# A change to a kernel

A Trainium2 kernel in raw Bass. Each change is traced through the code before it is run; then its result is given, and at the end why.

## The inputs

From the reference program:

~~~python
D_MODEL = 1024
BATCH = 1
SEQ = 512
DEPTH = 2
N_MIXERS = 2
N_A = (DEPTH + 1) // 2
N_B = DEPTH // 2
EPS = 1e-6
M_HEADS = 8
M_DV = D_MODEL // M_HEADS
M_DK = M_DV // 2
M_CHUNK = 128
GATE_CAP = 15.0
A_IN = 2 * M_HEADS * M_DK + 2 * D_MODEL + 2 * M_HEADS
G_CHUNK = 128
G_FFN = 4 * D_MODEL
G_HALF = G_FFN // 2
G_GROUP = 128
G_GROUPS = G_HALF // G_GROUP
FFN_HIDDEN = 4 * D_MODEL
DEPTH_2 = 1
Q_BLOCK = 128
H_A = 8
QK_NOPE = 128
QK_ROPE = 64
V_DIM = 128
Q_LORA = 256
KV_LORA = 128
ROPE_THETA = 10000.0
H_B = 16
KV_B = 4
GROUP = H_B // KV_B
HD_B = 64
WINDOW = 128
NUM_BUCKETS = 32
MAX_DISTANCE = 128
D_FF = 2816
CONV_W = 3
W_IN_SIZES = (Q_LORA, KV_LORA + QK_ROPE, H_B * HD_B, KV_B * HD_B, KV_B * HD_B, D_MODEL, D_MODEL)
W_IN_COLS = sum(W_IN_SIZES)
W_IN_SPLITS = tuple(int(s) for s in np.cumsum(W_IN_SIZES)[:-1])
_drawn_inputs = setup_inputs
def setup_inputs(seed=0):
    out = dict(first_inputs(seed))
    for name, value in second_inputs(seed + 1).items():
        if name != "x":
            out[name + "_2"] = value
    return out
def setup_inputs(seed=0):
    import zlib
    import numpy as np
    out = dict(_drawn_inputs(seed))
    spreads = {}
    factors = {'b_b_in': 7.853,
     'b_ln_g': 3.307,
     'b_ln_b': 8.0,
     'norm1_g_2': 5.248,
     'q_a_norm_g_2': 8.0,
     'kv_a_norm_g_2': 8.0,
     'sinks_2': 8.0,
     'conv_b_2': 19.99,
     'norm2_g_2': 7.882}
    for name, (base, spread) in spreads.items():
        noise = np.random.default_rng([zlib.crc32(name.encode()), seed]).standard_normal(out[name].shape)
        drawn = base * np.exp(spread * noise) if base else spread * noise
        out[name] = __import__('jax').numpy.asarray(drawn.astype(out[name].dtype))
    for name, factor in factors.items():
        out[name] = (out[name] * factor).astype(out[name].dtype)
    return out
~~~

## The kernel

This version passes the check below. Parts that the changes do not touch are left out, as marked.

~~~python
import math
from contextlib import ExitStack
import numpy as np
import concourse.bass as bass
from concourse import mybir
F32 = mybir.dt.float32
F32R = mybir.dt.float32r
I32 = mybir.dt.int32
ALU = mybir.AluOpType
ACT = mybir.ActivationFunctionType
AX = mybir.AxisListType.X
P = 128
S = 512
D = 1024
KB = D // P
NC = S // P
EPS = 1e-6
HID = 4 * D
HEADS = 8
# ... lines 20 to 23 left out
QL, KVL, ROPE = 256, 128, 64
WH, WKV, WD, SPAN = 16, 4, 64, 384
W_IN2 = QL + KVL + ROPE + WH * WD + 2 * WKV * WD + 2 * D
DFF = 2816
FB = DFF // P
TILE = 2048
# ... lines 30 to 34 left out
COL, at = {}, 0
for rows in ROWS:
    for name, n in rows:
        COL.setdefault(name, at)
# ... lines 39 to 45 stand in the diff
for name, tiles, blocks in PHASES:
    T0[name], N0[name] = t, n
    t, n = t + tiles, n + tiles * blocks
TOTAL_Q = n // 4
NORMS = [("x0", 8), ("q_lat", 2), ("kv_lat", 1), ("fin", 1)]
NI = {name: i for i, (name, _) in enumerate(NORMS)}
SQ0 = {name: sum(k for _, k in NORMS[:i]) for i, (name, _) in enumerate(NORMS)}
BOUNDS = {"a_out": 0, "ffn0": 1, "b_out": 2, "ffn1": 3, "out2": 4}
G0 = {"ffn0": 0, "ffn1": HID // P}
GHI0 = {"ffn0": 4, "ffn1": HID // P + 8}
PAIRS = {name: 4 * i for i, name in enumerate(["a_out last", "ffn0 first", "ffn0 last", "b_out last", "ffn1 first",
                                               "ffn1 last", "in2 first", "out2 last"])}
NEXT = {"a_out": "ffn0", "ffn0": "b_in", "b_out": "ffn1", "ffn1": "in2", "out2": "conv"}
HALF = S // 2
ADA_HEAD = 8
# ... lines 61 to 66 stand in the diff
PI_IN = float(np.nextafter(np.float32(math.pi), np.float32(0)))
def program(nc, A, out):
    ctx = ExitStack()
    with ctx:
# ... lines 71 to 75 left out
        region.at = base
# ... lines 77 to 80 left out
        def at(name, reg, shape, dt=F32, off=0):
            return nc.alloc_sbuf_tensor_at(name, shape, dt, offset=place[reg] + off)
# ... lines 83 to 90 left out
        def sem(name):
            if name not in sems:
                sems[name] = ctx.enter_context(nc.semaphore(name))
            return sems[name]
        X = at("x_res", "X", [P, KB, S])
        h_hi = at("h_hi", "H", [P, KB, S], F32R)
        h_lo = at("h_lo", "H", [P, KB, S], F32R, 16384)
        g_hi = at("g_hi", "G", [P, KB, S], F32R)
        g_lo = at("g_lo", "G", [P, KB, S], F32R, 16384)
        Y = at("y_acc", "Y", [P, KB, S])
        raw = [at(f"raw{i}", "RAW", [P, TILE], F32, i * 8192) for i in range(2)]
        w_hi = [at(f"w_hi{i}", "WHI", [P, TILE], F32R, i * 8192) for i in range(2)]
        w_lo = [at(f"w_lo{i}", "WLO", [P, TILE], F32R, i * 8192) for i in range(2)]
        ada_raw = at("ada_raw", "AD", [P, KB, 256])
        T = [at(f"tmp{i}", "T", [P, S], F32, i * 2048) for i in range(4)]
# ... lines 106 to 117 left out
        V = sm("vcols", [P, NCOL])
# ... lines 119 to 127 left out
        bank = [ctx.enter_context(nc.psum_tensor(f"bank{i}", [P, S], F32)) for i in range(8)]
# ... lines 129 to 182 left out
        qb = at("qb", "G", [P, KB, S])
        kb = at("kb", "G", [P, 2, S], F32, 16384)
        vb = at("vb", "G", [P, NC, 256], F32, 20480)
        qlat = at("qlat", "G", [P, 2, S], F32, 24576)
        ckv = at("ckv", "G", [P, 1, S], F32, 28672)
        krope = at("krope", "G", [P, 1, S], F32, 30720)
        qlat_lo = at("qlat_lo", "G", [P, 2, S], F32R, 24576)
        ckv_lo = at("ckv_lo", "G", [P, 1, S], F32R, 28672)
        qlat_hi = at("qlat_hi", "T", [P, 2, S], F32R)
# ... lines 192 to 200 stand in the diff
        sin = at("sin", "C", [P, S], F32, 2048)
        rt = [at(f"rope_tmp{i}", "S2", [P, S], F32, i * 2048) for i in range(2)]
        pos_i = at("pos_i", "Y", [P, S], I32)
# ... lines 204 to 208 left out
        w_bias = [at(f"w_bias{i}", "AD", [P, SPAN], F32, i * 2048) for i in range(2)]
        pt = rt + [at(f"probs_t{i}", "C", [P, S], F32, i * 2048) for i in range(2)]
        wa_p = at("wa_p", "Y", [P, 8, S])
# ... lines 212 to 214 left out
        def by_part(ap):
            x = ap[:, 0:1536].rearrange("p (k h d) -> p k h d", k=2, h=4)
            return x[:, :, :, 0:P], x[:, :, :, P:P + ROPE]
        def parts(ap):
            x = ap[:, 0:1536].rearrange("p (k n) -> p k n", k=2)
            return (x[:, :, 0:4 * P].rearrange("p k (h d) -> p k h d", h=4),
                    x[:, :, 4 * P:768].rearrange("p k (h d) -> p k h d", h=4))
        def r3(slot, kc=KB):
            return raw[slot][:, 0:kc * 256].rearrange("p (k n) -> p k n", k=kc)
        def cols(w, c0, n):
            return w.rearrange("(k p) n -> p k n", p=P)[:, :, bass.ds(c0, n)]
# ... lines 226 to 228 left out
        def f32(ap):
            return ap.bitcast(F32)
        @block.sync
        def _(sp):
            sp.dma_start(cst[:], A["cst"]).then_inc(sem("cst_in"), 16)
# ... lines 234 to 245 left out
            for a in range(ADA_HEAD):
                sp.dma_start(ada_head[a][:], cols(A["ada_w"][0], a * 256, 256)).then_inc(sem(f"ada_head{a // 2}"), 16)
            def tile_in(slot, dst, src, t):
                if t is not None:
                    sp.wait_ge(sem("split_done"), t - 1)
                sp.dma_start(dst, src).then_inc(sem(f"tile_in{slot}"), 16)
# ... lines 252 to 259 left out
            for i in range(2):
                sp.dma_start(gw_raw[:, :, 32 * i:32 * i + 8], cols(w, A_IN - 16 + 8 * i, 8)).then_inc(sem("gates_in"), 16)
# ... lines 262 to 264 left out
            def n_tiles(w, t0, n, c0=0):
                def body(i):
                    for s in range(2):
                        tile_in(s, r3(s), cols(w, (2 * i + s) * 256 + c0, 256), t0 + 2 * i + s)
                loop(sp, n // 2, body)
# ... lines 270 to 280 left out
            sp.dma_start(relb[:], A["rel_bias_2"]).then_inc(sem("t5_in"), 16)
            sp.dma_start(onehot[:], A["onehot"]).then_inc(sem("t5_in"), 16)
            sp.dma_start(bandm[:], A["bandm"]).then_inc(sem("t5_in"), 16)
# ... lines 284 to 286 left out
            sp.dma_start(bin_bc[:], row_bc(A["b_b_in"][:, 2 * D:4 * D])).then_inc(sem("bin_in"), 16)
# ... lines 288 to 291 left out
            sp.dma_start(lng_bc[:], row_bc(A["b_ln_g"])).then_inc(sem("sgu_in"), 16)
            sp.dma_start(lnb_bc[:], row_bc(A["b_ln_b"])).then_inc(sem("sgu_in"), 16)
            sp.dma_start(ws_raw[:], A["b_ws"][0].rearrange("g t s -> t g s")).then_inc(sem("sgu_in"), 16)
            n_tiles(A["b_w_in"][0], T0["b_in"] + 8, 8)
            sp.wait_ge(sem("ln_scaled"), NC)
            sp.dma_start(bs_bc[:].rearrange("p g t -> p (g t)"), row_bc(A["b_bs"])).then_inc(sem("bs_in"), 16)
            w2 = A["b_w_out"][0].rearrange("(g r) n -> r g n", r=D)
            for g in range(2):
                for j in range(4):
                    tile_in(j % 2, r3(j % 2), cols(w2[:, g, :], j * 256, 256), T0["b_out"] + 4 * g + j)
            ffn(1, T0["ffn1"])
            w, t0 = A["w_in_2"][0], T0["in2"]
            tile_in(0, r3(0), cols(w, 0, 256), t0)
            tile_in(1, r3(1)[:, :, 0:192], cols(w, QL, 192), t0 + 1)
            for half in range(2):
# ... lines 307 to 332 stand in the diff
                def ups(i, b0=b0, t0=t0):
                    for s in range(2):
                        tile_in(s, r3(s), cols(A["w_up_2"][0], 256 * i + b0 * P + s * DFF, 256), t0 + 2 * i + s)
                loop(sp, nb // 2, ups)
                t0 += nb
                for j in range(4):
                    src = down[:, b0:b0 + nb, j * 256:j * 256 + 256]
# ... lines 340 to 347 left out
        def _(pe):
            def evacuated(bk, q):
                pe.wait_ge(sem(f"evac{bk}"), q + 1)
            def tile(t, s, q, hi, lo, kc=KB, tok=False, ready=None):
                pe.wait_ge(sem("split_done"), t + 1)
                wh = w_hi[s][:, 0:kc * 256].rearrange("p (k n) -> p k n", k=kc)
                wl = w_lo[s][:, 0:kc * 256].rearrange("p (k n) -> p k n", k=kc)
                for b in range(2):
                    evacuated(2 * s + b, q)
                    for half in range(2 if tok else 1):
                        for k in range(kc):
                            if b == 0 and half == 0:
                                for which, n in ready or []:
                                    pe.wait_ge(which, n + k + 1)
                            if tok:
                                c = 2 * b + half
                                ab = [(hi[:, k, c * P:c * P + P], wh[:, k]), (hi[:, k, c * P:c * P + P], wl[:, k]),
                                      (lo[:, k, c * P:c * P + P], wh[:, k])]
                                o = bank[2 * s + b][:, half * 256:half * 256 + 256]
                            else:
                                bs = slice(b * P, b * P + P)
                                ab = [(wh[:, k, bs], hi[:, k]), (wh[:, k, bs], lo[:, k]), (wl[:, k, bs], hi[:, k])]
                                o = bank[2 * s + b][:]
                            for j, (x, y) in enumerate(ab):
                                mm = pe.matmul(o, x, y, start=(k == 0 and j == 0), stop=(k == kc - 1 and j == 2))
                    mm.then_inc(sem("block_done"), 1)
# ... lines 374 to 421 left out
            def pair(t, q, hi, lo, ready=None, between=None, within=None):
                for half in range(2):
                    hs = slice(half * HALF, half * HALF + HALF)
                    for m in range(4):
                        s, b = m // 2, m % 2
                        if half == 0:
                            pe.wait_ge(sem("split_done"), t + s + 1)
                            evacuated(m, q)
                        wh, wl = (w[s][:, 0:KB * 256].rearrange("p (k n) -> p k n", k=KB) for w in (w_hi, w_lo))
# ... lines 431 to 440 left out
                        mm.then_inc(sem("block_done" if half else "half_done"), 1)
# ... lines 442 to 602 left out
            for i in range(6):
                for s in range(2):
                    tile(2 * i + s, s, i, h_hi, h_lo, tok=i in (2, 3), ready=[(sem("h_ready"), 0)] if i == s == 0 else None)
# ... lines 606 to 614 left out
            pe.matmul(bank[6][0:WH, :], relb[:], onehot[:], start=True, stop=True).then_inc(sem("t5_mm"), 1)
# ... lines 616 to 641 left out
            for half in range(2):
                for s in range(2):
                    m = 2 * s + half
                    if half == 0:
                        pe.wait_ge(sem("split_done"), t0 + s + 1)
                    evacuated(m, q0)
                    wh, wl = (w[s][:].rearrange("p (k n) -> p k n", k=KB) for w in (w_hi, w_lo))
# ... lines 649 to 661 left out
                    mm.then_inc(sem("block_done"), 1)
# ... lines 663 to 684 left out
            t0, q0 = T0["b_out"], N0["b_out"] // 4
            for i in range(6):
                first = i < 4
                tile(t0 + i, i % 2, q0 + i // 2, h_hi if first else g_hi, h_lo if first else g_lo,
                     ready=[(sem("sgu_split"), 0 if first else 8)] if i in (0, 4) else None)
            boundary("b_out", t0 + 6, q0 + 3, g_hi, g_lo)
# ... lines 691 to 712 stand in the diff
                pe.wait_ge(sem("split_done"), t + 1)
                pe.wait_ge(sem("lat_split"), ready)
                for triples, kc in jobs:
                    evacuated(n % 4, n // 4)
                    for k in range(kc):
                        for j, (x, y) in enumerate(triples(k)):
                            mm = pe.matmul(bank[n % 4][:], x, y, start=(k == 0 and j == 0),
                                           stop=(k == kc - 1 and j == 2))
                    mm.then_inc(sem("block_done"), 1)
                    n += 1
            for i in range(2):
                wh, wl = (w[i][:, 0:1536].rearrange("p (k n) -> p k n", k=2) for w in (w_hi, w_lo))
# ... lines 725 to 727 left out
            for i in range(2):
                wh, wl = (w[i][:, 0:1024].rearrange("p (h d) -> p h d", h=4) for w in (w_hi, w_lo))
# ... lines 730 to 760 left out
            def la_pv(u):
                h, c = u // NC, u % NC
                pe.wait_ge(sem("att_pt"), u + 1)
                if c == 0 and h >= 2:
                    pe.wait_ge(sem("la_o"), h - 1)
# ... lines 766 to 769 left out
            units = HEADS * NC
            for u in range(units + LA_LAG + 2):
                if u < units:
# ... lines 773 to 775 left out
                if LA_LAG <= u < units + LA_LAG:
                    turn(0, u - LA_LAG, T[(u - LA_LAG) % 4], NC)
            def wa_span(c):
# ... lines 779 to 792 stand in the diff
                pe.wait_ge(sem("att_pt"), WA0 + u + 1)
                if c == 0 and h >= 4 and h % 2 == 0:
                    pe.wait_ge(sem("wa_o"), h // 2 - 1)
                r0 = 64 * (h % 2)
                kv, ks = h // 4, wa_span(c)
                for i, k in enumerate(ks):
# ... lines 799 to 804 stand in the diff
            for u in range(units + WA_LAG + 2):
                if u < units:
# ... lines 807 to 815 stand in the diff
            boundary("out2", t0 + 2, q0 + 1, h_hi, h_lo)
            def result_turn(b):
                o = bank[4 + b % 4 if b < 7 else 4]
# ... lines 819 to 825 left out
            for b0, nb in CONV:
                def ups(i, t0=t0, q0=q0, b0=b0):
                    for s in range(2):
                        tile(t0 + 2 * i + s, s, q0 + i, h_hi, h_lo, ready=h_halves("out2") if s == 0 and b0 == 0 else None)
                loop(pe, nb // 2, ups)
                t0, q0 = t0 + nb, q0 + nb // 2
                for j in range(4):
# ... lines 833 to 835 left out
                    tile(t0 + j, j % 2, q0 + j // 2, g_hi, g_lo, kc=nb, ready=[(sem("conv_g"), b0 + 2)] if j == 0 else None)
# ... lines 837 to 843 left out
        def _(act):
            def done(s, b, q):
                act.wait_ge(sem("block_done"), 4 * q + 2 * s + b + 1)
            def w_split(u, s, n):
                act.wait_ge(sem(f"tile_in{s}"), 16 * (u + 2))
                act.wait_ge(sem("block_done"), n)
                act.activation(w_hi[s][:], raw[s][:], ACT.Copy).then_inc(sem("hi_done"), 1)
            def step_end(u, s, q):
                w_split(u, s, 4 * q + 2 * s + 2)
            def ada_in(a, layer, piece):
                act.wait_ge(sem("ada_summed"), a)
                act.dma_start(ada_raw[:], cols(A["ada_w"][layer], piece * 256, 256)).then_inc(sem("ada_in"), 16)
# ... lines 856 to 868 left out
            def boundary(name, u, q, y, shift):
# ... lines 870 to 872 left out
                def rs_out(half, n):
                    act.wait_ge(sem(f"rs_ready{half}"), n + 1)
                    act.activation(rs_sb[:, hs[half]], bank[4 * half][:, 0:HALF], ACT.Copy).then_inc(sem(f"rs_out{half}"), 1)
# ... lines 876 to 921 left out
            for b in range(KB):
                act.wait_ge(sem("x_turned"), b + 1)
                act.activation(X[:, b], bank[b % 4][:], ACT.Copy).then_inc(sem("x_copied"), 1)
# ... lines 925 to 930 left out
            for s in range(2):
                act.wait_ge(sem(f"tile_in{s}"), 16)
                act.activation(w_hi[s][:], raw[s][:], ACT.Copy).then_inc(sem("hi_done"), 1)
            ada_in(ADA_HEAD, 0, ADA_HEAD)
            h_split(0)
            def a_in(i, kind, i0):
                for s in range(2):
                    q = i + i0
                    for b in range(2):
# ... lines 940 to 952 left out
                        x.then_inc(sem(f"evac{2 * s + b}"), 1)
# ... lines 954 to 956 left out
            def gate_step(t):
                if t == 0:
                    act.wait_ge(sem("gates_in"), 64)
                    act.activation(gw_hi[:], gw_raw[:], ACT.Copy).then_inc(sem("gw_hi"), 1)
                if 4 <= t < 8:
                    act.wait_ge(sem("k_turned"), t - 3)
                    act.activation(k_tok[:, t - 4], bank[6][:], ACT.Copy).then_inc(sem("k_tok"), 1)
# ... lines 964 to 988 left out
            for c in range(-1, NC):
# ... lines 990 to 995 left out
                for hg in range(2 if c >= 0 else 0):
                    act.wait_ge(sem("m_gated"), 2 * c + hg + 1)
                    act.activation(h_hi[:, hg:8:2, c * P:c * P + P],
                                   T[2 + hg][:].rearrange("p (h t) -> p h t", h=4), ACT.Copy).then_inc(sem("m_hi"), 1)
# ... lines 1000 to 1008 left out
            act.dma_start(t5_dram, bandm[:].unsqueeze(1).broadcast_to([WH, P, 512])).then_inc(sem("t5_out"), 16)
            def ffn(name, ada, shift):
                u0, q0 = T0[name] // 2, N0[name] // 4
                def hidden(m, j, ready, hs=slice(0, S), out_of=None, evac=True):
# ... lines 1013 to 1015 left out
                    if evac:
                        r.then_inc(sem(f"evac{m}"), 1)
# ... lines 1018 to 1020 left out
                    act.activation(g_hi[:, 2 * j + m % 2, hs], t, ACT.Copy).then_inc(sem("ffn_ghi"), 1)
                def group(g, ada=ada, last=False, first=False):
                    if first:
                        for half in range(2):
                            for m in range(4):
                                ready = ((sem("block_done"), 4 * q0 + m + 1) if half
# ... lines 1027 to 1030 left out
                    for j in range(2 if first else 0, 6 if last else 8):
# ... lines 1032 to 1034 left out
                        if j < 4:
                            for b in range(2):
                                act.wait_ge(sem("ffn_g"), G0[name] + 8 * g + 2 * j + b + 1)
                                hidden(2 * s + b, j, (sem("block_done"), 4 * q + 2 * s + b + 1))
# ... lines 1039 to 1048 left out
            def v_gelu(i, s, b):
                m = 2 * s + b
                act.wait_ge(sem(f"evac{m}"), q0 + i + 2)
# ... lines 1052 to 1063 left out
            def b_in_u(i):
                for s in range(2):
                    for b in range(2):
                        m = 2 * s + b
                        done(s, b, q0 + 4 + i)
                        act.activation(u_T[:, bass.ds(4 * i + m, 1), :].rearrange("p a n -> p (a n)"), bank[m][:],
                                       ACT.Gelu, bias=V[:, bass.ds(COL["b_b_in"] + 4 * i + m, 1)])\
                           .then_inc(sem(f"evac{m}"), 1)
                    step_end(u0 + 4 + i, s, q0 + 4 + i)
            loop(act, 4, b_in_u)
            for g in range(NSGU):
# ... lines 1075 to 1077 left out
                act.activation((h_hi if g < 8 else g_hi)[:, g % 8], u_T[:, g], ACT.Copy).then_inc(sem("sgu_hi"), 1)
# ... lines 1079 to 1086 left out
            for i in range(4):
                for s in range(2 if i else 0):
                    for b in range(2):
                        done(s, b, q0 + i)
                        m = 2 * s + b
                        src, scale = bank[m][:], 1.0
                        if i < 3:
                            dst, scale = qb[:, 4 * (i - 1) + m], WD ** -0.5
                        elif s == 0:
                            dst = kb[:, m]
# ... lines 1097 to 1103 stand in the diff
                        for m in range(4):
                            if half:
                                done(m // 2, m % 2, q0)
                            else:
                                act.wait_ge(sem("half_done"), PAIRS["in2 first"] + m + 1)
                            rows = slice(0, 64 if m == 3 else P)
                            dst = [qlat[:, 0], qlat[:, 1], ckv[:, 0], krope[0:64, 0]][m]
                            x = act.activation(dst[:, hs], bank[4 * half + m][rows, hs], ACT.Copy)
                            if half:
                                x.then_inc(sem(f"evac{m}"), 1)
                            if half and m % 2:
                                step_end(u0, m // 2, q0)
# ... lines 1116 to 1144 stand in the diff
            n, u0 = N0["low"], T0["low"] // 2
            for t, blocks in enumerate(LOW):
                for j in range(blocks):
                    act.wait_ge(sem("block_done"), n + 1)
                    if t < 2:
                        dst = qn[:, 4 * t + j] if j < 4 else qr[:, 2 * t + j - 4]
# ... lines 1151 to 1154 left out
                    act.activation(dst, bank[n % 4][:], ACT.Copy).then_inc(sem(f"evac{n % 4}"), 1)
                    n += 1
                w_split(u0 + t // 2, t % 2, n)
            scale = (P + ROPE) ** -0.5
            def turned_out(base, v, n):
# ... lines 1160 to 1162 left out
                act.activation(pt[v % 4][:, 0:n], bank[2 + v % 2][:, 0:n], ACT.Copy).then_inc(sem("att_pt"), 1)
            units = HEADS * NC
            for u in range(units + LA_LAG):
                if u < units:
# ... lines 1167 to 1169 left out
                    act.activation(T[u % 4][:], bank[4 + u % 4][:], ACT.Exp, bias=soft[:, 0, u % 8:u % 8 + 1], scale=scale,
                                   accum_out=soft[:, 1, u % 8:u % 8 + 1]).then_inc(sem("la_exp"), 1)
                if u >= LA_LAG:
                    turned_out(0, u - LA_LAG, S)
            units = WH * NC
# ... lines 1175 to 1180 stand in the diff
                    act.wait_ge(sem("wa_max"), h + 1)
                    i0 = 4 * (h % 2)
                    for k in range(NC):
                        n, i = 256 if k in (0, NC - 1) else SPAN, i0 + k
                        act.activation(wa_p[:, i, 0:n], wa_p[:, i, 0:n], ACT.Exp, bias=soft[:, 0, i:i + 1],
                                       accum_out=soft[:, 1, i:i + 1])
                    act.activation(soft[:, 3, i0:i0 + 4], soft[:, 0, i0:i0 + 4], ACT.Exp, bias=sink[:, h:h + 1])
# ... lines 1188 to 1194 stand in the diff
                step_end(u0, i, q0)
            boundary("out2", u0 + 1, q0 + 1, [X[:, b] for b in range(4, KB)], None)
            def result_copy(b):
                act.wait_ge(sem("res_turned"), b + 1)
                act.activation(x_out[:, :, b * P:b * P + P],
                               bank[4 + b % 4 if b < 7 else 4][:].rearrange("p (c n) -> p c n", c=NC), ACT.Copy)\
                   .then_inc(sem("out_copied"), 1)
            u0, q0 = T0["conv"] // 2, N0["conv"] // 4
            for gi, (b0, nb) in enumerate(CONV):
                def ups(i, u0=u0, q0=q0, b0=b0):
                    for s in range(2):
                        for b in range(2):
                            m = 2 * s + b
                            done(s, b, q0 + i)
                            act.wait_ge(sem("conv_g"), 2 * i + b0 + b + 1)
                            j = s * FB + b0 + 2 * i + b
                            act.activation(T[m][:], bank[m][:], ACT.Identity,
                                           bias=V[:, bass.ds(COL["conv_b_2"] + j, 1)],
                                           scale=V[:, bass.ds(COL["conv_w_2"] + 2 * FB + j, 1)]).then_inc(sem("conv_mid"), 1)
                        if s == 0:
                            for b in range(2):
                                act.wait_ge(sem(f"evac{b}"), q0 + i + 2)
                                act.activation(T[b][:], T[b][:], ACT.Silu).then_inc(sem("conv_silu"), 1)
                        else:
                            for b in range(2):
                                act.wait_ge(sem("conv_prod"), b0 + 2 * i + b + 1)
                                act.activation(g_hi[:, bass.ds(2 * i + b, 1), :].rearrange("p a n -> p (a n)"),
                                               T[2 + b][:], ACT.Copy).then_inc(sem("conv_hi"), 1)
# ... lines 1223 to 1238 left out
            for c in (1, 3):
                act.activation(x_out[:, c], x_out[:, c], ACT.Copy, scale=rstd[:, c:c + 1]).then_inc(sem("out_normed1"), 1)
        @block.vector
        def _(dve):
            def done(s, b, q):
                dve.wait_ge(sem("block_done"), 4 * q + 2 * s + b + 1)
            def w_rest(u, s):
                dve.wait_ge(sem("hi_done"), 2 * u + s + 3)
                dve.tensor_tensor(w_lo[s][:], raw[s][:], f32(w_hi[s][:]), ALU.subtract).then_inc(sem("split_done"), 1)
# ... lines 1248 to 1271 left out
            def make_h(gain, shift):
                dve.wait_ge(sem("rs_ready"), 1)
                def rest(b):
                    dve.wait_ge(sem("hi_ready"), b + 1)
                    dve.scalar_tensor_tensor(h_lo[:, b], T[b % 4][:], mods[:, shift + b:shift + b + 1], f32(h_hi[:, b]),
                                             ALU.add, ALU.subtract).then_inc(sem("h_ready"), 1)
# ... lines 1278 to 1283 left out
            def boundary(name, q, y, add, y_gain_, gain, shift):
# ... lines 1285 to 1287 left out
                def y_out(half, m):
                    if half:
                        done(m // 2, m % 2, q)
                    else:
                        dve.wait_ge(sem("half_done"), PAIRS[name + " last"] + m + 1)
# ... lines 1293 to 1297 left out
                    if half == 0:
                        i.then_inc(sem(f"evac{m}"), 1)
# ... lines 1300 to 1387 left out
                dve.wait_ge(sem("split_done"), T0[NEXT[name]] + 2)
# ... lines 1389 to 1394 left out
            def y_block(s, b, q, y, add, squared=False, first=False, last=False):
                done(s, b, q)
                m = 2 * s + b
                if add:
                    dve.tensor_tensor(y, y, bank[m][:], ALU.add).then_inc(sem(f"evac{m}"), 1)
                else:
                    dve.tensor_copy(y, bank[m][:]).then_inc(sem(f"evac{m}"), 1)
# ... lines 1402 to 1412 left out
            for b in range(4):
                dve.sem_inc(sem(f"evac{b}"), 1)
            dve.sem_inc(sem("ffn_g"), 4)
            dve.sem_inc(sem("conv_g"), 2)
# ... lines 1417 to 1439 left out
            dve.wait_ge(sem("split_done"), 2)
            def a_in(i, i0=0, gate=False):
                for s in range(2):
# ... lines 1443 to 1446 left out
                    if gate:
                        for b in range(2):
                            m = 2 * s + b
                            dve.wait_ge(sem(f"evac{m}"), i + i0 + 2)
# ... lines 1451 to 1546 left out
            for c in range(NC):
# ... lines 1548 to 1596 left out
                for hg in range(2):
                    dve.wait_ge(sem("m_hi"), 2 * c + hg + 1)
                    dve.tensor_tensor(h_lo[:, hg:8:2, cs], v4(T[2 + hg]), f32(h_hi[:, hg:8:2, cs]),
                                      ALU.subtract).then_inc(sem("mix_out"), 1)
# ... lines 1601 to 1610 left out
            dve.tensor_tensor(bandm[:], bank[6][0:WH, :], bandm[:], ALU.add).then_inc(sem("t5_row"), 1)
# ... lines 1612 to 1667 left out
            def v_biased(i, m):
                bias = bin_bc[:, bass.ds((2 * i + m // 2) * 256, 256)].unsqueeze(1).broadcast_to([P, 2, 256])
                dve.tensor_tensor(T[m][:].rearrange("p (c n) -> p c n", c=2),
                                  bank[m][:].rearrange("p (c n) -> p c n", c=2), bias, ALU.add)\
                   .then_inc(sem(f"evac{m}"), 1)
            dve.drain()
            for b in range(2):
                for s in range(2):
                    dve.wait_ge(sem("block_done"), 4 * q0 + 2 * b + s + 1)
# ... lines 1677 to 1717 left out
            def sgu_rest(g):
                dve.wait_ge(sem("sgu_hi"), g + 1)
                dve.tensor_tensor((h_lo if g < 8 else g_lo)[:, g % 8], u_T[:, g], f32((h_hi if g < 8 else g_hi)[:, g % 8]),
                                  ALU.subtract).then_inc(sem("sgu_split"), 1)
# ... lines 1722 to 1734 left out
            for i in range(6):
# ... lines 1736 to 1739 left out
                w_rest(u0 + i // 2, s)
            boundary("b_out", q0 + 3, [Y[:, b] for b in range(4, KB)], True, ycol[:, 2], hcol[:, 3], 48 + 24)
            ffn("ffn1", False, ycol[:, 3], col("norm1_g_2", 0, 8), None)
# ... lines 1743 to 1751 stand in the diff
            dve.drain()
            dve.tensor_copy(ang_k[:], ang_i[:])
            dve.drain()
# ... lines 1755 to 1758 left out
                src = ang_r
            dve.tensor_scalar(ang_r[:], ang_r[:], PI_IN, -PI_IN, ALU.min, ALU.max)
            dve.drain()
# ... lines 1762 to 1785 stand in the diff
                    dve.tensor_tensor(x, y, f32(hi), ALU.subtract)
                dve.drain().then_inc(sem("split_done"), 1)
            for t in range(4):
                w_rest(T0["low"] // 2 + t // 2, t % 2)
# ... lines 1790 to 1797 left out
            scale = (P + ROPE) ** -0.5
            units = HEADS * NC
            for u in range(units + LA_LAG + 4):
# ... lines 1801 to 1807 left out
                if 1 <= u <= units:
# ... lines 1809 to 1811 left out
                    dve.drain()
                    dve.tensor_scalar(T[v % 4][:], T[v % 4][:], soft[:, 2, i:i + 1], None, ALU.mult).then_inc(sem("att_p"), 1)
                v = u - LA_LAG - 3
# ... lines 1815 to 1821 stand in the diff
                h, c = u // NC, u % NC
                if u < units:
                    n, b0 = 256 if c in (0, NC - 1) else SPAN, P if c == 0 else 0
                    dve.wait_ge(sem("att_s"), WA0 + u + 1)
# ... lines 1826 to 1832 stand in the diff
                    dve.drain()
                    dve.tensor_reduce(soft[:, 0, i0:i0 + 4:3], wa_p[:, i0:i0 + 4:3, 0:256], AX, ALU.max)
                    dve.tensor_reduce(soft[:, 0, i0 + 1:i0 + 3], wa_p[:, i0 + 1:i0 + 3, 0:SPAN], AX, ALU.max)
# ... lines 1836 to 1838 left out
                if 1 <= h <= WH and c == 2:
# ... lines 1840 to 1845 left out
                    for k in range(NC):
                        n, i = 256 if k in (0, NC - 1) else SPAN, i0 + k
                        dve.tensor_scalar(wa_p[:, i, 0:n], wa_p[:, i, 0:n], soft[:, 2, i:i + 1], None, ALU.mult)\
                           .then_inc(sem("att_p"), 1)
# ... lines 1850 to 1862 stand in the diff
                    y_block(i, b, q0, X[:, 2 * i + b], True, True, i == b == 0)
                w_rest(u0, i)
            boundary("out2", q0 + 1, [X[:, b] for b in range(4, KB)], True, None, col("norm2_g_2", 0, 8), None)
            u0, q0 = T0["conv"] // 2, N0["conv"] // 4
            for gi, (b0, nb) in enumerate(CONV):
                def ups(i, u0=u0, q0=q0, b0=b0):
                    for s in range(2):
                        for b in range(2):
                            m = 2 * s + b
                            j = s * FB + b0 + 2 * i + b
                            dve.wait_ge(sem("conv_mid"), 2 * b0 + 4 * i + m + 1)
# ... lines 1874 to 1877 left out
                            dve.scalar_tensor_tensor(T[m][:, 0:S - 1], bank[m][:, 1:S], w2, T[m][:, 0:S - 1],
                                                     ALU.mult, ALU.add).then_inc(sem(f"evac{m}"), 1)
                        if s == 1:
                            dve.drain()
                            for b in range(2):
                                dve.wait_ge(sem("conv_silu"), b0 + 2 * i + b + 1)
                                dve.tensor_tensor(T[2 + b][:], T[b][:], T[2 + b][:], ALU.mult).then_inc(sem("conv_prod"), 1)
                            for b in range(2):
                                dve.wait_ge(sem("conv_hi"), b0 + 2 * i + b + 1)
                                gh, gl = (x[:, bass.ds(2 * i + b, 1), :].rearrange("p a n -> p (a n)") for x in (g_hi, g_lo))
                                dve.tensor_tensor(gl, T[2 + b][:], f32(gh), ALU.subtract).then_inc(sem("conv_g"), 1)
# ... lines 1889 to 1891 left out
                last = gi == len(CONV) - 1
# ... lines 1893 to 1908 left out
        def _(pool):
# ... lines 1910 to 1912 left out
            def boundary(name, t):
# ... lines 1914 to 1919 left out
                def w_rest(s):
                    pool.wait_ge(sem("hi_done"), t + s + 1)
                    pool.tensor_tensor(w_lo[s][:], raw[s][:], f32(w_hi[s][:]), ALU.subtract).then_inc(sem("split_done"), 1)
# ... lines 1923 to 1941 left out
            for s in range(2):
                pool.wait_ge(sem("hi_done"), s + 1)
                pool.tensor_tensor(w_lo[s][:], raw[s][:], f32(w_hi[s][:]), ALU.subtract).then_inc(sem("split_done"), 1)
# ... lines 1945 to 1954 left out
            for b in range(4):
                pool.wait_ge(sem(f"evac{b}"), N0["b_out"] // 4 + 1)
# ... lines 1957 to 1974 left out
    half = ROPE // 2
# ... lines 1976 to 2002 left out
~~~

## The check

Each version is built for the chip and then run in the instruction-level simulator with its race detector on. The run must end, and the outputs must be finite and agree with the reference within bounds. A version can fail by a data race, a semaphore race, a deadlock, NaN or inf, wrong values, a read of memory that it has not written, or a refusal by the build. The simulator fills memory that was never written with NaN and refuses most reads of bytes that still belong to an earlier tile.

## Change 1, to the kernel above

~~~diff
--- before.py
+++ after.py
@@ -39,7 +39,7 @@
         at += n
 NCOL = at
 PHASES = [("a_in", 12, 2), ("a_out", 4, 2), ("ffn0", 32, 2), ("b_in", 16, 2), ("b_out", 8, 2), ("ffn1", 32, 2),
-          ("in2", 16, 2), ("low", 4, 7), ("out2", 4, 2), ("conv", 34, 2)]
+          ("in2", 8, 2), ("low", 4, 7), ("gates", 8, 2), ("out2", 4, 2), ("conv", 34, 2)]
 LOW = [6, 6, 8, 8]
 CONV = [(0, 8), (8, 8), (16, 6)]
 T0, N0, t, n = {}, {}, 0, 0
@@ -61,6 +61,8 @@
 ADA_BY_PE = (3,)
 LA_LAG, WA_LAG = 2, 7
 WA0 = HEADS * NC
+GATE_TILES = [(half, j) for j in range(4) for half in (1, 0)]
+GATE0 = QL + KVL + ROPE + WH * WD + 2 * WKV * WD
 TWO_PI = 2 * math.pi
 PI_PARTS = [6.28125, math.floor((TWO_PI - 6.28125) * 2 ** 20) / 2 ** 20]
 PI_PARTS.append(TWO_PI - sum(PI_PARTS))
@@ -192,9 +194,10 @@
         ckv_hi = at("ckv_hi", "T", [P, 1, S], F32R, 4096)
         diag2 = at("diag2", "S2", [P, S])
         kbs = at("kb_swapped", "G", [P, 2, S], F32, 24576)
-        sig = at("sig", "U", [P, 2 * KB, S])
-        qn = at("qn", "H", [P, KB, S])
-        kn = at("kn", "H", [P, KB, S], F32, 16384)
+        qn = at("qn", "U", [P, KB, S])
+        kn = at("kn", "U", [P, KB, S], F32, 16384)
+        mix = at("mix", "U", [P, KB, S])
+        gate_t = at("gate_t", "U", [P, 8, S], F32, 16384)
         vl = at("v_lat", "Y", [P, NC, D])
         qr = at("qr", "AD", [P, 4, S])
         cos = at("cos", "C", [P, S])
@@ -307,26 +310,38 @@
                 sp.wait_ge(sem(f"h_ready{half}"), 8 * BOUNDS["ffn1"] + 8)
             sp.dma_start(pos_i[:], row_bc(A["positions_2"])).then_inc(sem("second_in"), 16)
             sp.dma_start(sink[:], row_bc(A["sinks_2"])).then_inc(sem("second_in"), 16)
-            n_tiles(w, t0 + 2, 14, QL + KVL + ROPE)
+            n_tiles(w, t0 + 2, 6, QL + KVL + ROPE)
             t0 = T0["low"]
             for i in range(2):
                 src = cols(A["w_q_b_2"][0], i * 768, 768)
                 tile_in(i, raw[i][:, 0:1536].rearrange("p (k n) -> p k n", k=2), src, t0 + i)
             for i in range(2):
                 tile_in(i, raw[i][:, 0:1024], A["w_kv_b_2"][0][:, i * 1024:i * 1024 + 1024], t0 + 2 + i)
-            n_tiles(A["w_out_2"][0], T0["out2"], 2)
+            def gate_tile(g):
+                half, j = GATE_TILES[g]
+                tile_in(g % 2, r3(g % 2), cols(w, GATE0 + half * D + j * 256, 256), T0["gates"] + g)
+            for g in range(2):
+                gate_tile(g)
             sp.wait_ge(sem("evac3"), N0["in2"] // 4 + 2)
             sp.dma_start(krope[64:128], krope[0:64]).then_inc(sem("krope_in"), 16)
             sp.wait_ge(sem("block_done"), N0["low"] + sum(LOW))
             for i in range(2):
                 sp.dma_start(kbs[64 * i:64 * i + 64], kb[64 - 64 * i:128 - 64 * i]).then_inc(sem("kbs_in"), 16)
+            for g in range(2, 4):
+                gate_tile(g)
             sp.wait_ge(sem("la_o"), HEADS)
             for h in range(WH):
                 if h >= 2:
                     sp.wait_ge(sem("wa_biased"), 4 * (h - 1))
                 skew = bass.AP(tensor=t5_dram.tensor, offset=h * P * 512 + 127, ap=[[511, P], [1, SPAN]])
                 sp.dma_start(w_bias[h % 2][:], skew).then_inc(sem(f"bias_in{h % 2}"), 16)
-            n_tiles(A["w_out_2"][0], T0["out2"] + 2, 2, 512)
+                if h % 2 and h >= 3:
+                    g = 4 + (h - 3) // 2
+                    if g < 8:
+                        gate_tile(g)
+                    else:
+                        tile_in(g % 2, r3(g % 2), cols(A["w_out_2"][0], (g - 8) * 256, 256), T0["out2"] + g - 8)
+            tile_in(1, r3(1), cols(A["w_out_2"][0], 768, 256), T0["out2"] + 3)
             down = A["w_down_2"][0].rearrange("(k p) n -> p k n", p=P)
             t0 = T0["conv"]
             for b0, nb in CONV:
@@ -691,22 +706,20 @@
             ffn("ffn1", "b_out", False)
             t0, q0 = T0["in2"], N0["in2"] // 4
             pair(t0, q0, h_hi, h_lo, "ffn1", *second_norm("ffn1"))
-            for i in range(1, 4):
-                for s in range(2):
-                    tile(t0 + 2 * i + s, s, q0 + i, h_hi, h_lo, tok=(i == 3 and s == 1))
+            for s in range(2):
+                tile(t0 + 2 + s, s, q0 + 1, h_hi, h_lo)
             stats("q_lat", [T[0], T[1]])
             pe.wait_ge(sem("sq_ready"), SQ0["kv_lat"] + 1)
             for c in range(NC):
                 mm = pe.matmul(bank[4][:, c:c + 1], T[2][:, c * P:c * P + P], ones[:, 0:1], start=(c == 0),
                                stop=(c == NC - 1), skip_group_check=True)
             mm.then_inc(sem("sq_used"), 1)
-            tile(t0 + 8, 0, q0 + 4, h_hi, h_lo)
+            tile(t0 + 4, 0, q0 + 2, h_hi, h_lo)
             spread("q_lat")
             spread("kv_lat", bank[5][:], diag2)
-            tile(t0 + 9, 1, q0 + 4, h_hi, h_lo)
-            with pe.Fori(1, 4) as i:
-                for s in range(2):
-                    tile(t0 + 8 + 2 * i + s, s, q0 + 4 + i, h_hi, h_lo)
+            tile(t0 + 5, 1, q0 + 2, h_hi, h_lo)
+            tile(t0 + 6, 0, q0 + 3, h_hi, h_lo)
+            tile(t0 + 7, 1, q0 + 3, h_hi, h_lo, tok=True)
             t0, n = T0["low"], N0["low"]
             def low(s, t, jobs, ready):
                 nonlocal n
@@ -779,14 +792,14 @@
                 return list(range(max(0, c - 1), min(NC, c + 2)))
             def wa_scores(u):
                 h, c = u // NC, u % NC
-                if u >= 4:
-                    pe.wait_ge(sem("wa_biased"), u - 3)
+                if u >= 3:
+                    pe.wait_ge(sem("wa_biased"), u - 2)
                 kv = h // 4
                 r = slice(64 * (h % 2), 64 * (h % 2) + 64)
                 keys = (kb if kv % 2 == h % 2 else kbs)[r, kv // 2, :]
                 ks = wa_span(c)
                 n = len(ks) * P
-                pe.matmul(bank[4 + u % 4][:, 0:n], qb[r, h // 2, c * P:c * P + P], keys[:, ks[0] * P:ks[0] * P + n],
+                pe.matmul(bank[4 + u % 3][:, 0:n], qb[r, h // 2, c * P:c * P + P], keys[:, ks[0] * P:ks[0] * P + n],
                           start=True, stop=True).then_inc(sem("att_s"), 1)
             def wa_pv(u):
                 h, c = u // NC, u % NC
@@ -799,6 +812,21 @@
                     mm = pe.matmul(bank[(h // 2) % 2][r0:r0 + 64, c * P:c * P + P], vb[:, k, kv * 64:kv * 64 + 64],
                                    pt[u % 4][:, i * P:i * P + P], start=(i == 0), stop=(i == len(ks) - 1))
                 mm.then_inc(sem("att_pv"), 1)
+            def gate_step_k(n):
+                i, k = n // KB, n % KB
+                g, b = i // 2, i % 2
+                s = g % 2
+                if k == 0:
+                    if b == 0:
+                        pe.wait_ge(sem("split_done"), T0["gates"] + g + 1)
+                    if i:
+                        last = N0["gates"] + i - 1
+                        pe.wait_ge(sem(f"evac{last % 4}"), last // 4 + 2)
+                wh, wl = (w[s][:].rearrange("p (k n) -> p k n", k=KB)[:, k, b * P:b * P + P] for w in (w_hi, w_lo))
+                for j, (x, y) in enumerate([(wh, h_hi[:, k]), (wh, h_lo[:, k]), (wl, h_hi[:, k])]):
+                    mm = pe.matmul(bank[7][:], x, y, start=(k == 0 and j == 0), stop=(k == KB - 1 and j == 2))
+                if k == KB - 1:
+                    mm.then_inc(sem("block_done"), 1)
             pe.wait_ge(sem("kbs_in"), 32)
             units = WH * NC
             pe.wait_ge(sem("la_o"), HEADS)
@@ -807,9 +835,13 @@
                     wa_scores(u)
                 if WA_LAG + 2 <= u:
                     wa_pv(u - WA_LAG - 2)
+                if u < units:
+                    gate_step_k(2 * u)
                 if WA_LAG <= u < units + WA_LAG:
                     v = u - WA_LAG
                     turn(WA0, v, wa_p[:, v % 8], len(wa_span(v % NC)))
+                if u < units:
+                    gate_step_k(2 * u + 1)
             t0, q0 = T0["out2"], N0["out2"] // 4
             for i in range(2):
                 tile(t0 + i, i % 2, q0 + i // 2, h_hi, h_lo, ready=[(sem("mixed"), 0)] if i == 0 else None)
@@ -1097,7 +1129,19 @@
                         else:
                             dst = vb[:, 2 * b:2 * b + 2, :].rearrange("p c n -> p (c n)")
                         act.activation(dst, src, ACT.Copy, scale=scale).then_inc(sem(f"evac{m}"), 1)
-                    step_end(u0 + i, s, q0 + i)
+                    if i < 3:
+                        step_end(u0 + i, s, q0 + i)
+                        continue
+                    act.wait_ge(sem(f"tile_in{s}"), 16 * (u0 + i + 2))
+                    done(s, 1, q0 + i)
+                    for x, y in zip(parts(w_hi[s]), by_part(raw[s])):
+                        act.activation(x, y, ACT.Copy)
+                    act.drain().then_inc(sem("hi_done"), 1)
+                if i == 2:
+                    for j in range(3):
+                        act.wait_ge(sem("lat_normed"), j + 1)
+                        act.activation([qlat_hi[:, 0], qlat_hi[:, 1], ckv_hi[:, 0]][j],
+                                       [qlat[:, 0], qlat[:, 1], ckv[:, 0]][j], ACT.Copy).then_inc(sem("lat_hi"), 1)
                 if i == 0:
                     for half in range(2):
                         hs = slice(half * HALF, half * HALF + HALF)
@@ -1116,29 +1160,6 @@
                     act.drain()
                     for j, x in enumerate([qlat[:, 0], qlat[:, 1], ckv[:, 0]]):
                         act.activation(T[j][:], x, ACT.Square).then_inc(sem("sq_ready"), 1)
-            def gates(i, low=False):
-                for s in range(2):
-                    for b in range(2):
-                        m = 2 * s + b
-                        done(s, b, q0 + 4 + i)
-                        act.activation(sig[:, bass.ds(4 * i + m, 1), :].rearrange("p a n -> p (a n)"), bank[m][:],
-                                       ACT.Sigmoid).then_inc(sem(f"evac{m}"), 1)
-                    if not low:
-                        step_end(u0 + 4 + i, s, q0 + 4 + i)
-                        continue
-                    act.wait_ge(sem(f"tile_in{s}"), 16 * (u0 + 4 + i + 2))
-                    done(s, 1, q0 + 4 + i)
-                    for x, y in zip(parts(w_hi[s]), by_part(raw[s])):
-                        act.activation(x, y, ACT.Copy)
-                    act.drain().then_inc(sem("hi_done"), 1)
-            gates(0)
-            for j in range(3):
-                act.wait_ge(sem("lat_normed"), j + 1)
-                act.activation([qlat_hi[:, 0], qlat_hi[:, 1], ckv_hi[:, 0]][j], [qlat[:, 0], qlat[:, 1], ckv[:, 0]][j],
-                               ACT.Copy).then_inc(sem("lat_hi"), 1)
-            with act.Fori(1, 3) as i:
-                gates(i)
-            gates(3, True)
             act.wait_ge(sem("angles"), 1)
             act.activation(sin[:], ang_r[:], ACT.Sin)
             act.activation(cos[:], ang_c[:], ACT.Sin).then_inc(sem("sincos"), 1)
@@ -1175,6 +1196,15 @@
             act.wait_ge(sem("la_o"), HEADS)
             for u in range(4, units + WA_LAG):
                 h, c = u // NC - 1, u % NC
+                if c == 0 and u <= units:
+                    i = u // NC - 1
+                    n = N0["gates"] + i
+                    act.wait_ge(sem("block_done"), n + 1)
+                    if i >= 8:
+                        act.wait_ge(sem("gate_used"), 2 * (i // 4 - 2) + i % 2 + 1)
+                    act.activation(gate_t[:, i % 8], bank[7][:], ACT.Tanh, scale=0.5).then_inc(sem(f"evac{n % 4}"), 1)
+                    if i % 2:
+                        w_split((T0["gates"] + i // 2) // 2, i // 2 % 2, n + 1)
                 if u >= WA_LAG:
                     turned_out(WA0, u - WA_LAG, 256 if (u - WA_LAG) % NC in (0, NC - 1) else SPAN)
                 if h < WH and c == 0:
@@ -1188,7 +1218,7 @@
                     act.drain().then_inc(sem("wa_exp"), 1)
             for b in range(KB):
                 act.wait_ge(sem("mix_ready"), b + 1)
-                act.activation(h_hi[:, b], sig[:, b], ACT.Copy).then_inc(sem("mix_hi"), 1)
+                act.activation(h_hi[:, b], mix[:, b], ACT.Copy, scale=0.5).then_inc(sem("mix_hi"), 1)
             u0, q0 = T0["out2"] // 2, N0["out2"] // 4
             for i in range(2):
                 y_squares(i, [X[:, 2 * i + b] for b in range(2)])
@@ -1743,9 +1773,9 @@
             u0, q0 = T0["in2"] // 2, N0["in2"] // 4
             dve.wait_ge(sem("second_in"), 32)
             dve.tensor_copy(pos_f[:], pos_i[:])
-            for i in range(4):
-                for s in range(2):
-                    w_rest(u0 + i, s)
+            for s in range(2):
+                w_rest(u0, s)
+            dve.drain()
             dve.tensor_scalar(pos_f[:], pos_f[:], inv_freq, None, ALU.mult)
             dve.drain()
             dve.tensor_scalar(ang_i[:], pos_f[:], 1.0 / TWO_PI, None, ALU.mult)
@@ -1762,24 +1792,23 @@
             dve.scalar_tensor_tensor(ang_c[:], ang_r[:], -1.0, ang_r[:], ALU.mult, ALU.min)
             dve.drain()
             dve.tensor_scalar(ang_c[:], ang_c[:], TWO_PI / 4, None, ALU.add).then_inc(sem("angles"), 1)
+            for s in range(2):
+                w_rest(u0 + 1, s)
             variance("q_lat", QL)
             diagonal("q_lat")
             variance("kv_lat", KVL, bank[4][:, 0:NC])
             diagonal("kv_lat", diag2)
-            w_rest(u0 + 4, 0)
+            w_rest(u0 + 2, 0)
             dve.wait_ge(sem("rs_ready"), NI["kv_lat"] + 1)
             for x, gain, r in [(qlat[:, 0], col("q_a_norm_g_2", 0), RS), (qlat[:, 1], col("q_a_norm_g_2", 1), RS),
                                (ckv[:, 0], col("kv_a_norm_g_2"), bank[5])]:
                 dve.scalar_tensor_tensor(x, x, gain, r[:], ALU.mult, ALU.mult).then_inc(sem("lat_normed"), 1)
-            w_rest(u0 + 4, 1)
+            w_rest(u0 + 2, 1)
             for j in range(3):
                 dve.wait_ge(sem("lat_hi"), j + 1)
                 o, x, hi = [(qlat_lo[:, 0], qlat[:, 0], qlat_hi[:, 0]), (qlat_lo[:, 1], qlat[:, 1], qlat_hi[:, 1]),
                             (ckv_lo[:, 0], ckv[:, 0], ckv_hi[:, 0])][j]
                 dve.tensor_tensor(o, x, f32(hi), ALU.subtract).then_inc(sem("lat_split"), 1)
-            with dve.Fori(1, 3) as i:
-                for s in range(2):
-                    w_rest(u0 + 4 + i, s)
             for s in range(2):
                 dve.wait_ge(sem("hi_done"), T0["low"] + s + 1)
                 for x, y, hi in zip(parts(w_lo[s]), by_part(raw[s]), parts(w_hi[s])):
@@ -1815,7 +1844,7 @@
                 if v >= 0 and v % NC == NC - 1:
                     h = v // NC
                     dve.wait_ge(sem("att_pv"), v + 1)
-                    dve.tensor_tensor(sig[:, h], sig[:, h], bank[h % 2][:], ALU.mult).then_inc(sem("la_o"), 1)
+                    dve.tensor_copy(mix[:, h], bank[h % 2][:]).then_inc(sem("la_o"), 1)
             dve.wait_ge(sem("second_in"), 32)
             units = WH * NC
             for u in range(units + WA_LAG + 4):
@@ -1826,7 +1855,7 @@
                     dve.wait_ge(sem(f"bias_in{h % 2}"), 16 * (h // 2 + 1))
                     if u >= 8:
                         dve.wait_ge(sem("att_turned"), WA0 + u - 7)
-                    dve.tensor_tensor(wa_p[:, u % 8, 0:n], bank[4 + u % 4][:, 0:n], w_bias[h % 2][:, b0:b0 + n], ALU.add)\
+                    dve.tensor_tensor(wa_p[:, u % 8, 0:n], bank[4 + u % 3][:, 0:n], w_bias[h % 2][:, b0:b0 + n], ALU.add)\
                        .then_inc(sem("wa_biased"), 1)
                 if u < units and c == NC - 1:
                     i0 = 4 * (h % 2)
@@ -1850,13 +1879,23 @@
                 v = u - WA_LAG - 3
                 if v >= 0 and v % (2 * NC) == 2 * NC - 1:
                     b = v // (2 * NC)
+                    ib = 4 * (b // 2) + b % 2
+                    n = N0["gates"] + ib + 2
+                    dve.wait_ge(sem(f"evac{n % 4}"), n // 4 + 2)
+                    g_b, g_a = gate_t[:, ib % 8], gate_t[:, (ib + 2) % 8]
+                    dve.scalar_tensor_tensor(mix[:, b], g_a, 1.0, mix[:, b], ALU.add, ALU.mult)
                     dve.wait_ge(sem("att_pv"), WA0 + v + 1)
-                    dve.tensor_tensor(sig[:, 8 + b], sig[:, 8 + b], bank[b % 2][:], ALU.mult).then_inc(sem("wa_o"), 1)
+                    dve.scalar_tensor_tensor(g_b, g_b, 1.0, bank[b % 2][:], ALU.add, ALU.mult).then_inc(sem("wa_o"), 1)
                     dve.drain()
-                    dve.tensor_tensor(sig[:, b], sig[:, b], sig[:, 8 + b], ALU.add).then_inc(sem("mix_ready"), 1)
+                    dve.tensor_tensor(mix[:, b], mix[:, b], g_b, ALU.add).then_inc(sem("mix_ready"), 1)
+                    dve.drain().then_inc(sem("gate_used"), 1)
+                if 10 <= u and (u - 10) % 8 == 0 and (u - 10) // 8 < 8:
+                    g = (u - 10) // 8
+                    w_rest((T0["gates"] + g) // 2, g % 2)
             for b in range(KB):
                 dve.wait_ge(sem("mix_hi"), b + 1)
-                dve.tensor_tensor(h_lo[:, b], sig[:, b], f32(h_hi[:, b]), ALU.subtract).then_inc(sem("mixed"), 1)
+                dve.scalar_tensor_tensor(h_lo[:, b], mix[:, b], 0.5, f32(h_hi[:, b]), ALU.mult, ALU.subtract)\
+                   .then_inc(sem("mixed"), 1)
             u0, q0 = T0["out2"] // 2, N0["out2"] // 4
             for i in range(2):
                 for b in range(2):
~~~

### Trace

1. The hunks in order.
 - `PHASES`: in2 8 tiles, new "gates" 8 tiles, moving low's T0/N0. `GATE_TILES` and `GATE0` are new.
 - Buffers: `qn`, `kn` move from H to U; `mix` aliases `qn`, `gate_t` aliases `kn`; `sig` goes.
 - SP: gate tiles after low and inside the bias loop; out2 tiles follow.
 - PE: shorter in2; scores on banks 4 to 6; `gate_step_k` on bank 7.
 - ACT: low split at i == 3, latent split at i == 2, Tanh gates, scaled `h_hi`.
 - DVE: angles earlier, w_rest reordered, `mix`/`gate_t` arithmetic, semaphore `gate_used`, weight splits in the attention loop.

2. Phase numbers. Tiles before in2: 12+4+32+16+8+32 = 104. So in2 = 104, low = 112, gates = 116, out2 = 124, conv = 128. Blocks: in2 208, low 224, gates 252, out2 268, all multiples of 4. In2 loads 2 + 6 tiles, and 6·256 = 1536 = 1024 + 512, the q, k and v columns. V is tile 111, which has `tok=True`.

3. Can the in2 reorder deadlock? PE runs 106, 107, stats, 108, spreads, 109, 110, 111. DVE runs w_rest(52) for 106/107, angles, w_rest(53) for 108/109, then variance, so 108 is split before DVE needs stats. `w_rest(u0 + 2, 0)` (110) needs ACT after block 108; `rs_ready` needs the spreads, which need only the diagonals already made. `w_rest(u0 + 2, 1)` (111) needs tile 109 done, behind the spreads. ACT reaches `lat_normed` after both i == 2 splits, then DVE makes `lat_split`. No cycle. `qlat_hi` overwrites T after PE stats used it, since normalization follows those stats.

4. The removed gate block carried the low split. The new one waits `16 * (u0 + i + 2)` = 16·57, the 57th load of each slot, tiles 112/113, plus `done(s, 1, q0 + i)`. DVE waits `hi_done` >= 113/114. The angle chain starts sooner; `dve.drain()` now separates `pos_f` from its user. The addresses of `pos_f` and `ang_*` are left out, so nothing is concluded about them.

5. Are U's aliases safe? The old `sig` spanned 16·2048 = 32768 bytes, and `kn` or `gate_t` at 16384 plus 8·2048 ends there. `mix[:, h]` is written after `att_pv` of head h's last unit, later than every score of head h, so `qn[:, h]` is dead. `gate_t` is written after ACT's `la_o` >= 8, when all `kn` reads are over. Each reader sees bytes written under its own name.

6. H stays live for the gates. ACT writes `h_hi` only after its loop, which at u = 64 waited for gate block 15; DVE writes `h_lo` after `mix_hi`. All gate matmuls have completed by then.

7. Banks. `u >= 3` waits `wa_biased` >= u − 2: at u = 3, unit 0 has left bank 4; at u = 63, 61 means unit 60 left bank 4+0. Bank 7 is idle after `la_o` >= 8. Gate i waits the previous evacuation: i = 1 waits evac0 >= 63+2. The first out2 tile asks evac0 >= 68, and block 264 supplies 66+2 = 68. The `mixed` wait stands before its first matmul, covering attention's reads of banks 0 to 3. PSUM users on different engines therefore do not meet on bank 7 or a score bank.

8. Gate counts. 64 units times 2 steps is 128 = 16·8. ACT handles block i at u = 4i+4, PE finished it at u = 4i+3. `w_split` after g splits tile 118+g, waiting for load number 60 on slot 0 at g = 0, which is tile 118. DVE does `w_rest` at u = 10+8g with `hi_done` >= 119+g; PE needs it at u = 8g+16. Last, g = 7 at u = 66 splits tile 125, inside range 75.

9. Does SP starve the bias loads? At h = 3 gate tile 4 waits `split_done` >= 119, supplied by DVE u = 10; bias 4 is needed at u = 16. At h = 11 tile 124 waits 123, from u = 42, bias 12 at u = 48. At h = 15 tile 126 waits 125 (u = 58), then 127 waits 126 (u = 66). No cycle. Gate tiles 2 and 3 precede the `la_o` wait but need only low's splits.

10. Does ACT's new wait close a cycle? ACT u = 12 waits gate block 2 (PE u = 8..11). PE at u = 11 issues turn(4), needing `att_p` for head 1 from DVE u = 10, which needs `wa_exp` from ACT u = 8. ACT u = 8 waits gate block 1, finished at PE u = 7. PE u = 12 starts block 3 and waits evacuation of block 2, which ACT gives before its own exp. It advances. DVE u = 10 then waits the g = 0 split, done at ACT u = 8.

11. Gate slots. Order is half 1 then half 0 per j, so output b uses blocks ib = 4(b//2)+b%2 (wa) and ib+2 (la). b = 0: 0, 2; b = 7: 13, 15. The evac wait is n//4+2 of ib+2, at ACT u = 64 for b = 7, DVE u = 73. Does it cover `g_b`? Block ib's evacuation gates PE's next block, whose `block_done` gates ACT, so the chain is transitive. Reuse: i = 8 waits `gate_used` >= 1, i = 9 waits 2, i = 10 waits 1, i = 12 waits 3, i = 15 waits 4: each is the user of that slot. b = 0 is used at DVE u = 17, ACT i = 8 at u = 36.

12. Arithmetic. sigmoid(x) = (1 + tanh(x/2))/2. DVE forms (g_a+1)·la + (g_b+1)·wa with a drain before the sum; 0.5 enters both `h_hi` and `h_lo`. Each new vector operation has one PSUM input, as the Trainium skill's PSUM page allows, and ACT may read PSUM. Columns GATE0 and GATE0+D match the old `sig` halves.

13. `tile_in`, `hi_done`, `block_done` and `split_done` keep ordered producers through these phases: each next DMA on a slot waits the split that followed the earlier load, so no wait is met by another load.

14. No fault follows from the printed lines. The riskiest new access is ACT's Tanh write into `gate_t[:, i % 8]`, over `kn` and reused slots; `act.wait_ge(sem("la_o"), HEADS)` and the `gate_used` wait close it. Left-out aliases of the angle buffers remain the residual risk. The forecast is a pass.

Verdict before the run: it passes the check (chance of passing: 85 in 100).

### Result

The version passed the check. It also gave the right result on a Trainium2 chip.

## Why change 1 passed

A near version failed with a data race:

~~~text
RaceCondition: Single-core race (core 0)
READ(pos_f_160) without proper synchronization with prior op WRITE(pos_f_160) which is DVE instruction #1325, but this READ is only synchronized with DVE instructions through #1324.
Prior Instruction I-16098 : DVE TensorCopy wait:S[second_in]>=32 out=[dt.float32@pos_f_160_set:[[512, 128], [1, 512]]] in=[dt.int32@pos_i_159_set:[[512, 128], [1, 512]]] 
[cut]
~~~

From that version to this one:

~~~diff
--- before.py
+++ after.py
@@ -1197,4 +1197,13 @@
             for u in range(4, units + WA_LAG):
                 h, c = u // NC - 1, u % NC
+                if c == 0 and u <= units:
+                    i = u // NC - 1
+                    n = N0["gates"] + i
+                    act.wait_ge(sem("block_done"), n + 1)
+                    if i >= 8:
+                        act.wait_ge(sem("gate_used"), 2 * (i // 4 - 2) + i % 2 + 1)
+                    act.activation(gate_t[:, i % 8], bank[7][:], ACT.Tanh, scale=0.5).then_inc(sem(f"evac{n % 4}"), 1)
+                    if i % 2:
+                        w_split((T0["gates"] + i // 2) // 2, i // 2 % 2, n + 1)
                 if u >= WA_LAG:
                     turned_out(WA0, u - WA_LAG, 256 if (u - WA_LAG) % NC in (0, NC - 1) else SPAN)
@@ -1208,15 +1217,4 @@
                     act.activation(soft[:, 3, i0:i0 + 4], soft[:, 0, i0:i0 + 4], ACT.Exp, bias=sink[:, h:h + 1])
                     act.drain().then_inc(sem("wa_exp"), 1)
-                if u % NC == 0 and u <= units:
-                    i = u // NC - 1
-                    n = N0["gates"] + i
-                    act.wait_ge(sem("block_done"), n + 1)
-                    if i >= 8:
-                        act.wait_ge(sem("gate_used"), 2 * (i // 4 - 2) + i % 2 + 1)
-                    act.activation(gate_t[:, i % 8], bank[7][:], ACT.Tanh, scale=0.5).then_inc(sem("gate_tanh"), 1)
-                    act.wait_ge(sem("gate_tanh"), i + 1)
-                    act.sem_inc(sem(f"evac{n % 4}"), 1)
-                    if i % 2:
-                        w_split((T0["gates"] + i // 2) // 2, i // 2 % 2, n + 1)
             for b in range(KB):
                 act.wait_ge(sem("mix_ready"), b + 1)
@@ -1778,4 +1776,5 @@
             for s in range(2):
                 w_rest(u0, s)
+            dve.drain()
             dve.tensor_scalar(pos_f[:], pos_f[:], inv_freq, None, ALU.mult)
             dve.drain()
@@ -1882,5 +1881,6 @@
                     b = v // (2 * NC)
                     ib = 4 * (b // 2) + b % 2
-                    dve.wait_ge(sem("gate_tanh"), ib + 3)
+                    n = N0["gates"] + ib + 2
+                    dve.wait_ge(sem(f"evac{n % 4}"), n // 4 + 2)
                     g_b, g_a = gate_t[:, ib % 8], gate_t[:, (ib + 2) % 8]
                     dve.scalar_tensor_tensor(mix[:, b], g_a, 1.0, mix[:, b], ALU.add, ALU.mult)
~~~

The easiest place to break is `pos_f`. `dve.tensor_copy(pos_f[:], pos_i[:])` writes it, and `dve.tensor_scalar(pos_f[:], pos_f[:], inv_freq, ...)` reads it on the same engine. Earlier, eight `w_rest` calls stood between them. From the third on, the `hi_done` wait likely also covered the copy: ACT's split of tile 108 waits for tile 106's blocks, and PE started those only after a DVE `split_done` increment issued after the copy. The change leaves two calls, for tiles 106 and 107. Their `hi_done` waits go back to tiles 104 and 105, split before the copy, so they prove nothing about it.

The near version shows that gap: the READ of `pos_f` is ordered only through DVE #1324, while the copy is #1325. The added `dve.drain()` closes it. The rule comes from the message; the Trainium skill's page "VectorE: DVE Perf Modes" agrees that a same-engine read-after-write is not safe by itself. It also measured that one intervening DVE operation removes the stale read, and the near version has two, so harm on a chip is unlikely (not run).

The gates hold too: PE waits on `evac` before reusing bank 7, and `gate_used` protects `gate_t` slots. The near version also differed there, but its message does not name those lines.

The trace in hindsight. Step 4 decided it, by placing `dve.drain()` between `pos_f` and its user. It did not say that the removed `w_rest` waits had given the order before, and step 14 named the `gate_t` write as the riskiest access instead. Step 12 is false in "Each new vector operation has one PSUM input": the new `g_a` product and the final sum into `mix[:, b]` have none, so the right count is at most one. The other printed numbers recount correctly, among them 104, 252, 268, the 57th and 60th loads and the `gate_used` values 1, 2, 1, 3, 4. Step 10 used DVE lines left out for `att_p`. The pass settles the open doubt over the left-out angle-buffer addresses for this version.

To carry over. When cross-engine waits are moved out from between a VectorE write and its VectorE reader, check whether a remaining wait traces back to an increment on that write or on a later VectorE compute instruction, or whether a drain stands between them.
